# Two transformer layers: conv, MLA, FFN, mLSTM, band attention and PEER

A Trainium2 kernel in raw Bass, and a series of changes to it. Each change is traced through the code, then its result is given.

The kernel streams weight blocks through a ring of three slots in `raw`; the scalar engine rounds each block into `wh` and the vector engine writes the remainder into `wl`, so that `three` forms each product from three matmuls. The tensor engine accumulates into the `wk` and `acc` banks, and the scalar and vector engines read the results, apply activations and split them again into high and low parts. Every engine runs its own instruction stream, and counting semaphores order them: `block_used` frees ring slots, and pairs such as `hid_hi` and `hid_lo` mark the two halves of a split. The counts for the norms are computed from the list `NORMS`. Reuse of a buffer by the scalar or vector engine also needs a semaphore wait or an explicit drain; the wait can be on the earlier reader or on a later compute instruction of the same queue, directly or through another engine that has waited for it.

## The inputs

The reference program's inputs, by name, type and shape:

~~~text
x: float32 [1, 256, 1024]
positions: int32 [1, 256]
conv_norm_g: float32 [1, 1024]
conv_w_in: float32 [1, 1024, 3072]
conv_w: float32 [1, 3, 1024]
conv_w_out: float32 [1, 1024, 1024]
conv_ffn_norm_g: float32 [1, 1024]
conv_ffn_w13: float32 [1, 1024, 5632]
conv_ffn_w2: float32 [1, 2816, 1024]
kv_norm_g: float32 [1024]
w_dkv: float32 [1024, 320]
kv_latent_norm_g: float32 [256]
w_ukv: float32 [256, 2048]
mla_norm_g: float32 [1, 1024]
mla_w_dq: float32 [1, 1024, 384]
mla_q_norm_g: float32 [1, 384]
mla_w_uq: float32 [1, 384, 1536]
mla_w_o: float32 [1, 1024, 1024]
mla_ffn_norm_g: float32 [1, 1024]
mla_ffn_w13: float32 [1, 1024, 5632]
mla_ffn_w2: float32 [1, 2816, 1024]
final_norm_g: float32 [1024]
c_2: float32 [1, 1024]
w_ada_2: float32 [1, 1024, 6144]
b_ada_2: float32 [1, 6144]
norm1_g_2: float32 [1, 1024]
w_in_2: float32 [1, 1024, 5640]
conv_w_2: float32 [1, 4, 1024]
conv_b_2: float32 [1, 1024]
b_igate_2: float32 [1, 4]
b_fgate_2: float32 [1, 4]
rel_bias_2: float32 [1, 8, 257]
mlstm_norm_g_2: float32 [1, 512]
w_branch_a_2: float32 [1, 512, 1024]
w_branch_b_2: float32 [1, 512, 1024]
w_out_2: float32 [1, 1024, 1024]
norm2_g_2: float32 [1, 1024]
w_peer_q_2: float32 [1, 1024, 2048]
peer_sub_keys_2: float32 [1, 8, 2, 128, 128]
peer_u_2: float32 [1, 16384, 1024]
peer_v_2: float32 [1, 16384, 1024]
final_g_2: float32 [1024]
~~~

## The kernel

This version passes the check below. Parts that the changes do not touch are left out, as marked.

~~~python
from contextlib import ExitStack
import numpy as np
import concourse.bass as bass
from concourse import mybir
ALU = mybir.AluOpType
ACT = mybir.ActivationFunctionType
F32 = mybir.dt.float32
F32R = mybir.dt.float32r
U32 = mybir.dt.uint32
I32 = mybir.dt.int32
AX = mybir.AxisListType.X
P = 128
T = 256
TB = T // P
D = 1024
DC = D // P
FF = 2816
FT = FF // P
HEADS = 8
NOPE, ROPE = 128, 64
KVR, QR = 256, 384
KC, QC = KVR // P, QR // P
EPS = 1e-6
MLA_SCALE = float(NOPE + ROPE) ** -0.5
CW = 3
CK = 4
AH, AHD = 8, 64
BH, BD = 4, 128
CHUNK, CLIP = 64, 128
PH, NK, TOPK = 8, 128, 16
NEG = -1e30
LOWEST = -3e38
ROUND = 12582912.0
TWO_PI_PARTS = (6.28125, 1.935303211212158203125e-3, 3.9683743166540886e-09)
PI_BELOW = 3.1415925
RING = 3
LEAD = 2
STAGES = [("conv_in", 3 * DC), ("conv_out", DC), ("ffn1", 3 * FT), ("latent", 7), ("uq", 6), ("ukv", 4),
          ("attn_out", DC), ("ffn2", 3 * FT), ("proj", 45), ("branch", DC), ("mix_out", DC),
          ("peer_q", 2 * PH), ("peer", 2 * NK)]
FIRST = {}
BLOCKS = 0
for _name, _count in STAGES:
    FIRST[_name] = BLOCKS
    BLOCKS += _count
NORMS = [("conv", DC, 1), ("ffn1", DC, 1), ("mla", DC, 2), ("qlat", QC, 1), ("kvlat", KC, 1), ("ffn2", DC, 1),
         ("final", DC, 0), ("mix", DC, 1), ("peer", DC, 1), ("final2", DC, 0)]
NORM_NO = {n: i for i, (n, _, _) in enumerate(NORMS)}
GAIN = {}
GAINS = 0
for _name, _count in [("conv", DC), ("ffn1", DC), ("kv", DC), ("mla", DC), ("kvlat", KC), ("qlat", QC), ("ffn2", DC),
                      ("final", DC), ("norm1", DC), ("norm2", DC), ("final2", DC), ("mlstm", BH), ("c", DC),
                      ("b_ada", 6 * DC), ("conv_w", CW * DC), ("conv2_w", CK * 2 * BH), ("conv2_b", 2 * BH),
                      ("inv_freq", 1)]:
    GAIN[_name] = GAINS
    GAINS += _count
def block_no(const, trip=None, per_trip=1):
    return (const, trip, per_trip)
def number(block):
    const, trip, per_trip = block
    return const if trip is None else const + trip * (RING * per_trip)
def lap(block):
    const, trip, per_trip = block
    return const // RING if trip is None else const // RING + trip * per_trip
def after(block, k):
    return (block[0] + k,) + block[1:]
def wait(eng, sem, value):
    if isinstance(value, int) and value <= 0:
        return
    eng.wait_ge(sem, value)
CONST = {}
CONSTS = 0
# ... lines 73 to 76 left out
def build(nc, stream, ada, gains, consts, positions, x_in, band_bias, gate_bias, sub_keys, out):
    with ExitStack() as ctx:
        place = [(nc.sbuf_base + 63) // 64 * 64]
        def sem(name):
            return ctx.enter_context(nc.semaphore(name))
        def sb(name, shape, dt=F32):
            t = nc.alloc_sbuf_tensor_at(name, shape, dt, offset=place[0])
            place[0] += (int(np.prod(shape[1:])) * 4 + 31) // 32 * 32
            assert place[0] <= nc.sbuf_usable_end, (name, place[0])
            return t
# ... lines 87 to 124 left out
        place[0] = shared
        z = sb("z", [P, T + CW - 1])
        gc = sb("gc", [P, T])
        cv = sb("cv", [P, 3, T])
# ... lines 129 to 133 left out
        ang = sb("ang", [P, 8, T])
        lat = sb("lat", [P, KC + QC, T])
        lath = sb("lath", [P, KC + QC, T], F32R)
        latl = sb("latl", [P, KC + QC, T], F32R)
        kpe = sb("kpe", [P, 2, T])
        qn = sb("qn", [P, HEADS, T])
# ... lines 140 to 181 left out
        wk = ctx.enter_context(nc.psum_tensor("wk", [P, 4, 512], F32))
        acc = ctx.enter_context(nc.psum_tensor("acc", [P, 4, 512], F32))
        def acc_tile(j):
            return acc[:, j // 2, (j % 2) * T:(j % 2 + 1) * T]
# ... lines 186 to 194 left out
        rooted = sem("rooted")
        scaled = sem("scaled")
        normed_hi = sem("normed_hi")
        normed = sem("normed")
        gate_copied = sem("gate_copied")
        gated = sem("gated")
        conved = sem("conved")
        conved_hi = sem("conved_hi")
        conved_lo = sem("conved_lo")
        res_add = sem("res_add")
        silu_ready = sem("silu_ready")
        hid_ready = sem("hid_ready")
        hid_hi = sem("hid_hi")
        hid_lo = sem("hid_lo")
        lat_read = sem("lat_read")
        uq_read = sem("uq_read")
        ukv_read = sem("ukv_read")
# ... lines 212 to 273 left out
        def const(name):
            a, b = CONST[name]
            return cst[:, a:b]
        def gain(name, k=0):
            return gv[:, GAIN[name] + k:GAIN[name] + k + 1]
        def squares_before(name):
            return sum(n for _, n, _ in NORMS[:NORM_NO[name]])
        def scaled_before(name):
            return sum(n * max(k, 1) for _, n, k in NORMS[:NORM_NO[name]])
        def normed_before(name):
            return sum(n * k for _, n, k in NORMS[:NORM_NO[name]])
        added = {name: i * DC for i, name in enumerate(["conv_out", "ffn1", "attn_out", "ffn2", "mix_out", "peer"])}
        def attention_base(kind):
            return 0 if kind == "latent" else HEADS
        block = ctx.enter_context(nc.Block())
        CONST_LOADS = 4
        @block.sync
        def _(sp):
# ... lines 292 to 298 left out
            for n in range(BLOCKS // RING * RING, BLOCKS):
                sp.wait_ge(lo_ready, n - RING + 1)
                sp.dma_start(raw[:, n % RING], stream[n]).then_inc(raw_in[n % RING], 16)
            sp.wait_ge(scaled, scaled_before("final2") + DC)
            sp.dma_start(out, sq[:]).then_inc(out_sent, 16)
            sp.wait_ge(out_sent, 16)
# ... lines 305 to 307 left out
            def load(n):
                part, k = divmod(n, DC)
                pool.dma_start(ada_w[:, n % 2], ada[k * P:(k + 1) * P, part * D:(part + 1) * D]).then_inc(ada_in[n % 2], 16)
# ... lines 311 to 333 left out
        def _(pe):
            def three(out_ap, a_hi, a_lo, b_hi, b_lo, start, stop, skip=False):
                pe.matmul(out_ap, a_hi, b_hi, start=start, stop=False, skip_group_check=skip)
                pe.matmul(out_ap, a_hi, b_lo, start=False, stop=False, skip_group_check=skip)
                return pe.matmul(out_ap, a_lo, b_hi, start=False, stop=stop, skip_group_check=skip)
            def ready(blk):
                pe.wait_ge(lo_ready, number(blk) + 1)
            def piece(w, blk, lo, hi):
                return w[:, blk[0] % RING, lo:hi]
            def features(blk, bank, ah, al, first_wait=None):
                ready(blk)
                for c in range(DC):
                    if first_wait is not None:
                        pe.wait_ge(normed, first_wait + c + 1)
                    mm = three(wk[:, bank, 0:T], piece(wh, blk, c * P, c * P + P), piece(wl, blk, c * P, c * P + P),
                               ah[:, c], al[:, c], c == 0, c == DC - 1)
                mm.then_inc(block_used, 1)
            def tokens(blk, bank, ah, al, n, first_wait=None):
                ready(blk)
                if first_wait is not None:
                    pe.wait_ge(normed, first_wait + DC)
                for b in range(TB):
                    for c in range(DC):
                        mm = three(wk[:, bank, b * P:b * P + n], ah[:, c, b * P:(b + 1) * P], al[:, c, b * P:(b + 1) * P],
                                   piece(wh, blk, c * P, c * P + n), piece(wl, blk, c * P, c * P + n), c == 0, c == DC - 1)
                mm.then_inc(block_used, 1)
            def norm_sums(name):
                n = NORMS[NORM_NO[name]][1]
                base = squares_before(name)
                for c in range(n):
                    pe.wait_ge(squares, base + c + 1)
                    mm = pe.matmul(wk[:, 3, 0:T], const("ones"), sq[:, c], start=c == 0, stop=c == n - 1)
                mm.then_inc(summed, 1)
            pe.wait_ge(const_in, 16 * CONST_LOADS)
            norm_sums("conv")
            def conv_tile(c, blk, first):
                wait(pe, gate_copied, c)
                features(blk, 0, xh, xl, normed_before("conv") if first else None)
                wait(pe, gated, c)
                features(after(blk, 1), 1, xh, xl)
                wait(pe, conved, c)
                features(after(blk, 2), 2, xh, xl)
# ... lines 376 to 378 left out
            def add_out(stage, ah, al, done, count):
                for c in range(DC):
                    blk = block_no(FIRST[stage] + c)
                    if c == 0:
                        pe.wait_ge(done, count)
                    wait(pe, res_add, added[stage] + c - 2 if c >= RING else 0)
                    features(blk, blk[0] % RING, ah, al)
            add_out("conv_out", yh, yl, conved_lo, DC)
            def ffn(stage, norm, turn):
                first = FIRST[stage]
                base = turn * FT
                def w2(blk, j, start, stop):
                    ready(blk)
                    pe.wait_ge(hid_lo, base + j + 1)
                    for o in range(DC):
                        mm = three(acc_tile(o), piece(wh, blk, o * P, o * P + P), piece(wl, blk, o * P, o * P + P),
                                   hidh[:], hidl[:], start and o % 2 == 0, stop, skip=True)
                    mm.then_inc(block_used, 1)
# ... lines 397 to 400 left out
                def triple(j, blk, start):
                    pe.wait_ge(silu_ready, base + j)
                    features(blk, b0, xh, xl)
                    pe.wait_ge(hid_ready, base + j)
                    features(after(blk, 1), (b0 + 1) % RING, xh, xl)
                    w2(after(blk, 2), j - 1, start, False)
# ... lines 407 to 413 left out
            for k in range(7):
                blk = block_no(FIRST["latent"] + k)
                wait(pe, lat_read, k - 2)
                if k == 0:
                    features(blk, blk[0] % RING, xh, xl, base)
# ... lines 419 to 425 left out
            norm_sums("kvlat")
            pe.wait_ge(normed, normed_before("qlat") + QC)
            for k in range(6):
                blk = block_no(FIRST["uq"] + k)
                wait(pe, uq_read, k - 2)
                ready(blk)
                for t in range(2):
                    for c in range(QC):
                        at = (t * QC + c) * P
                        mm = three(wk[:, k % RING, t * T:(t + 1) * T], piece(wh, blk, at, at + P), piece(wl, blk, at, at + P),
                                   lath[:, KC + c], latl[:, KC + c], c == 0, c == QC - 1)
                mm.then_inc(block_used, 1)
            pe.wait_ge(normed, normed_before("kvlat") + KC)
            pe.wait_ge(uq_read, 6)
            for k in range(4):
# ... lines 441 to 444 left out
                if k < 2:
                    for t in range(4):
                        for c in range(KC):
                            at = c * 512 + t * P
                            mm = three(wk[:, b + t // 2, (t % 2) * T:(t % 2 + 1) * T], piece(wh, blk, at, at + P),
                                       piece(wl, blk, at, at + P), lath[:, c], latl[:, c], c == 0, c == KC - 1)
                else:
                    for t in range(TB):
                        for c in range(KC):
                            mm = three(wk[:, b + t], lath[:, c, t * P:(t + 1) * P], latl[:, c, t * P:(t + 1) * P],
                                       piece(wh, blk, c * 512, c * 512 + 512), piece(wl, blk, c * 512, c * 512 + 512),
                                       c == 0, c == KC - 1)
                mm.then_inc(block_used, 1)
            def attention(kind):
# ... lines 459 to 476 left out
                def turn(i):
                    n = h0 + i
                    wait(pe, pt_ready, n - 1)
                    for b in range(TB):
                        pe.wait_ge(probs, TB * n + b + 1)
                        for k in range(b + 1):
                            at = (b + k) * P
                            mm = pe.transpose(acc[:, n % 2, at:at + P], pr[:, b, k * P:(k + 1) * P], const("ident"))
                    mm.then_inc(turned, 1)
# ... lines 486 to 515 left out
            add_out("attn_out", yh, yl, mixed_lo, HEADS)
            ffn("ffn2", "ffn2", 1)
            norm_sums("final")
            pe.wait_ge(ada_added, 6 * (DC - 1))
# ... lines 520 to 524 left out
            pe.wait_ge(mod_ready, 1)
            base = normed_before("mix")
            for k in range(45):
                blk = block_no(FIRST["proj"] + k)
# ... lines 529 to 533 left out
                if k == 0:
                    tokens(blk, bank, xh, xl, 2 * BH, base)
                elif 9 <= k < 17:
                    tokens(blk, bank, xh, xl, P)
# ... lines 538 to 572 left out
            pe.wait_ge(mixed_lo, HEADS + AH // 2)
            pe.wait_ge(m_lo, BH)
            for k in range(DC):
                blk = block_no(FIRST["branch"] + k)
# ... lines 577 to 583 left out
                mm.then_inc(block_used, 1)
            add_out("mix_out", xh, xl, branch_lo, DC)
            norm_sums("peer")
            base = normed_before("peer")
            for k in range(2 * PH):
                blk = block_no(FIRST["peer_q"] + k)
                wait(pe, qp_ready, k - 2)
                features(blk, blk[0] % RING, xh, xl, base if k == 0 else None)
            pe.wait_ge(qp_ready, 2 * PH)
            pe.wait_ge(band_in, 48)
# ... lines 594 to 606 left out
            def gate_group(g, par, first):
                pe.wait_ge(hot_ready, g + 1)
                wait(pe, gates_kept, g - 1 if not first else 0)
                for j in range(4):
                    mm = pe.matmul(wk[:, par, j * P:(j + 1) * P], hot[:, par, 1, j], hot[:, par, 0, j], start=True, stop=True)
                mm.then_inc(hot_used, 1)
# ... lines 613 to 615 left out
                for par in range(2):
                    gate_group(i * 2 + par, par, False)
            p0 = FIRST["peer"]
            def experts_in(blk, bank):
                features(blk, bank, xh, xl)
            def experts_out(blk, i, k, start, stop):
                ready(blk)
                pe.wait_ge(w_lo, i + 1)
                for o in range(DC):
                    mm = three(acc_tile(o), piece(wh, blk, o * P, o * P + P), piece(wl, blk, o * P, o * P + P),
                               ph[:, k], pl[:, k], start and o % 2 == 0, stop, skip=True)
                mm.then_inc(block_used, 1)
            pe.wait_ge(gates_kept, T // 4)
            experts_in(block_no(p0), 0)
            def pair(i, k, blk, start):
                wait(pe, act_ready, i)
                experts_in(blk, (k + 1) % RING)
                experts_out(after(blk, 1), i, k, start, False)
            pair(0, 0, block_no(p0 + 1), True)
            with pe.Fori(0, (NK - 2) // RING) as t:
                for k in range(RING):
                    pair(t * RING + (1 + k), (1 + k) % RING, block_no(p0 + 3 + 2 * k, t, 2), False)
            experts_out(block_no(p0 + 2 * NK - 1), NK - 1, (NK - 1) % RING, False, True)
            norm_sums("final2")
        @block.scalar
        def _(sc_e):
            def hi(blk):
                n = number(blk)
                sc_e.wait_ge(raw_in[blk[0] % RING], (lap(blk) + 1) * 16)
                wait(sc_e, block_used, n - (RING - 1))
                nc.scalar.activation(wh[:, blk[0] % RING], raw[:, blk[0] % RING], ACT.Copy).then_inc(hi_ready, 1)
            def ahead(blk):
                if blk[1] is None and blk[0] + LEAD >= BLOCKS:
                    return
                hi(after(blk, LEAD))
            def used(blk):
                sc_e.wait_ge(block_used, number(blk) + 1)
            def norm(name, src, src_sem=None, src_base=0, splits=(), sources=None):
                n = NORMS[NORM_NO[name]][1]
                sc0 = scaled_before(name)
                wait(sc_e, normed, normed_before(name))
                for c in range(n):
                    if src_sem is not None:
# ... lines 659 to 663 left out
                for s, (dst, off, b) in enumerate(splits):
                    for c in range(n):
                        sc_e.wait_ge(scaled, sc0 + s * n + c + 1)
                        if b is None:
                            ins = nc.scalar.activation(dst[:, off + c], sq[:, c], ACT.Copy)
# ... lines 669 to 682 left out
            hi(block_no(1))
            norm("conv", h, splits=[(xh, 0, None)])
            def conv_tile(c, blk):
                ahead(blk)
                used(blk)
                wait(sc_e, gated, c)
                nc.scalar.activation(gc[:], wk[:, 0, 0:T], ACT.Copy).then_inc(gate_copied, 1)
                ahead(after(blk, 1))
                ahead(after(blk, 2))
                sc_e.wait_ge(conved, c + 1)
                dst = yh[:, c] if isinstance(c, int) else yh[:, bass.ds(c, 1)].rearrange("p a t -> p (a t)")
                nc.scalar.activation(dst, cv[:, 2], ACT.Copy).then_inc(conved_hi, 1)
# ... lines 695 to 699 left out
            def ffn(stage, norm_name, turn, res):
                first = FIRST[stage]
                base = turn * FT
                b0 = first % RING
                norm(norm_name, h, res_add, res, splits=[(xh, 0, None)])
                def silu(blk, j):
                    used(blk)
                    wait(sc_e, hid_ready, base + j)
                    nc.scalar.activation(sg[:], wk[:, b0, 0:T], ACT.Silu).then_inc(silu_ready, 1)
                def split_hid(j, used_before):
                    sc_e.wait_ge(hid_ready, base + j + 1)
                    sc_e.wait_ge(block_used, used_before)
                    nc.scalar.activation(hidh[:], hid[:], ACT.Copy).then_inc(hid_hi, 1)
# ... lines 713 to 715 left out
                def triple(j, blk):
                    ahead(blk)
                    split_hid(j - 1, number(blk))
                    silu(blk, j)
                    ahead(after(blk, 1))
                    ahead(after(blk, 2))
# ... lines 722 to 726 left out
                ahead(last)
            ffn("ffn1", "ffn1", 0, 0)
            norm("mla", h, res_add, DC, splits=[(xh, 0, None), (yh, 0, None)])
            for k in range(7):
                ahead(block_no(FIRST["latent"] + k))
            norm("qlat", lat[:, KC:], lat_read, 4, splits=[(lath, KC, None)])
            norm("kvlat", lat, splits=[(lath, 0, None)])
            for k in range(6):
                ahead(block_no(FIRST["uq"] + k))
# ... lines 736 to 763 left out
            for c in range(DC):
                ahead(block_no(FIRST["attn_out"] + c))
            ffn("ffn2", "ffn2", 1, 2 * DC)
            norm("final", h, res_add, 3 * DC)
            norm("mix", h, scaled, scaled_before("final"), splits=[(xh, 0, 0)])
            for k in range(45):
                blk = block_no(FIRST["proj"] + k)
# ... lines 771 to 837 left out
            def gate_group(g, par):
                sc_e.wait_ge(hot_used, g + 1)
                tok = gates[:, bass.ds(g * 4, 4)].rearrange("p t k -> p (t k)")
                nc.scalar.activation(tok, wk[:, par], ACT.Copy).then_inc(gates_kept, 1)
# ... lines 842 to 845 left out
            def activate(blk, i, bank):
                used(blk)
                wait(sc_e, w_ready, i)
                nc.scalar.activation(act[:], wk[:, bank, 0:T], ACT.Gelu_apprx_tanh).then_inc(act_ready, 1)
            ahead(block_no(p0))
            activate(block_no(p0), 0, 0)
            def pair(i, k, blk):
                sc_e.wait_ge(w_ready, i + 1)
                wait(sc_e, block_used, number(blk) - 4)
                nc.scalar.activation(ph[:, k], w32[:], ACT.Copy).then_inc(w_hi, 1)
                ahead(blk)
                activate(blk, i + 1, (k + 1) % RING)
                ahead(after(blk, 1))
# ... lines 859 to 868 left out
        def _(dve):
            v = nc.vector
            done = [0]
            def chain(ins):
                done[0] += 1
                ins.then_inc(step, 1)
                dve.wait_ge(step, done[0])
            def lo(blk):
                s = blk[0] % RING
                dve.wait_ge(hi_ready, number(blk) + 1)
                v.tensor_tensor(wl[:, s], raw[:, s], wh[:, s].bitcast(F32), ALU.subtract).then_inc(lo_ready, 1)
            def ahead(blk):
                if blk[1] is None and blk[0] + LEAD >= BLOCKS:
                    return
                lo(after(blk, LEAD))
            def used(blk):
                dve.wait_ge(block_used, number(blk) + 1)
            def norm(name, src, splits=(), dst=None):
                n = NORMS[NORM_NO[name]][1]
                sc0, hi0 = scaled_before(name), normed_before(name)
                dve.wait_ge(rooted, NORM_NO[name] + 1)
                wait(dve, scaled, sc0)
                wait(dve, normed, hi0)
                chain(v.reciprocal(rs[:], sd[:]))
                def scale(g, c, to):
                    v.scalar_tensor_tensor(out=to, in0=src[:, c], scalar=g(c), in1=rs[:], op0=ALU.mult,
                                           op1=ALU.mult).then_inc(scaled, 1)
                if dst is not None:
                    for c in range(n):
                        scale(dst[0], c, dst[1][:, c])
                    return
                for s, (g, th, tl, off, shift) in enumerate(splits):
                    def rest(c):
                        dve.wait_ge(normed_hi, hi0 + s * n + c + 1)
                        a, b = sq[:, c], th[:, off + c].bitcast(F32)
                        if shift is None:
                            ins = v.tensor_tensor(tl[:, off + c], a, b, ALU.subtract)
                        else:
                            ins = v.scalar_tensor_tensor(out=tl[:, off + c], in0=a, in1=b, op0=ALU.add, op1=ALU.subtract,
                                                         scalar=mod[:, shift * DC + c:shift * DC + c + 1])
                        ins.then_inc(normed, 1)
                    for c in range(n):
                        if s > 0:
                            dve.wait_ge(normed, hi0 + (s - 1) * n + c + 1)
                        scale(g, c, sq[:, c])
                        if c >= 1:
                            rest(c - 1)
                    rest(n - 1)
            def gain_of(name):
                return lambda c: gain(name, c)
            def columns(t, base=0):
                return lambda c: t[:, base + c:base + c + 1]
            v.memset(cols[:, 0:1], EPS).then_inc(set_up, 1)
            v.memset(cols[:, 1:2], float(np.pi / 2)).then_inc(set_up, 1)
            v.memset(cols[:, 2:3], 0.0).then_inc(set_up, 1)
            v.memset(cols[:, 3:4], 1.0).then_inc(set_up, 1)
            v.memset(z[:, 0:CW - 1], 0.0).then_inc(set_up, 1)
            dve.wait_ge(set_up, 5)
            dve.wait_ge(const_in, 16 * CONST_LOADS)
# ... lines 928 to 935 left out
            v.scalar_tensor_tensor(out=ang[:, 4], in0=ang[:, 3], scalar=-1.0, in1=ang[:, 3], op0=ALU.mult, op1=ALU.max
                                   ).then_inc(angles, 1)
            lo(block_no(0))
            lo(block_no(1))
            norm("conv", h, splits=[(gain_of("conv"), xh, xl, 0, None)])
            def conv_tile(c, blk):
                def at(t, k=0, width=1):
                    return t[:, bass.ds(c * width + k, 1)] if not isinstance(c, int) else \
                        t[:, c * width + k:c * width + k + 1]
                w0 = GAIN["conv_w"]
                taps = gv[:, w0:w0 + CW * DC]
                base = c * (CW + 1)
                ahead(blk)
                used(after(blk, 1))
                dve.wait_ge(gate_copied, c + 1)
                wait(dve, conv_step, c * CW)
                wait(dve, conved_lo, c)
                v.tensor_tensor(z[:, CW - 1:], gc[:], wk[:, 1, 0:T], ALU.mult).then_inc(gated, 1)
                ahead(after(blk, 1))
                dve.wait_ge(gated, c + 1)
                v.tensor_scalar(cv[:, 0], z[:, 0:T], at(taps, 0, CW), None, ALU.mult).then_inc(conv_step, 1)
                dve.wait_ge(conv_step, c * CW + 1)
                v.scalar_tensor_tensor(out=cv[:, 1], in0=z[:, 1:T + 1], scalar=at(taps, 1, CW), in1=cv[:, 0],
                                       op0=ALU.mult, op1=ALU.add).then_inc(conv_step, 1)
                dve.wait_ge(conv_step, c * CW + 2)
                v.scalar_tensor_tensor(out=cv[:, 0], in0=z[:, 2:T + 2], scalar=at(taps, 2, CW), in1=cv[:, 1],
                                       op0=ALU.mult, op1=ALU.add).then_inc(conv_step, 1)
                ahead(after(blk, 2))
                dve.wait_ge(conv_step, c * CW + 3)
                used(after(blk, 2))
                v.tensor_tensor(cv[:, 2], cv[:, 0], wk[:, 2, 0:T], ALU.mult).then_inc(conved, 1)
                dve.wait_ge(conved_hi, c + 1)
                tile = (lambda t: t[:, c]) if isinstance(c, int) else \
                    (lambda t: t[:, bass.ds(c, 1)].rearrange("p a t -> p (a t)"))
                v.tensor_tensor(tile(yl), cv[:, 2], tile(yh).bitcast(F32), ALU.subtract).then_inc(conved_lo, 1)
            conv_tile(0, block_no(0))
            with dve.Fori(1, DC) as c:
                conv_tile(c, block_no(0, c))
            def add_out(stage, factor=None):
                for c in range(DC):
                    blk = block_no(FIRST[stage] + c)
                    ahead(blk)
                    used(blk)
                    src = wk[:, blk[0] % RING, 0:T]
                    if factor is None:
                        ins = v.tensor_tensor(h[:, c], h[:, c], src, ALU.add)
                    else:
                        ins = v.scalar_tensor_tensor(out=h[:, c], in0=src, scalar=factor(c), in1=h[:, c], op0=ALU.mult,
                                                     op1=ALU.add)
                    ins.then_inc(res_add, 1)
            add_out("conv_out")
            def ffn(stage, norm_name, turn):
                first = FIRST[stage]
                base = turn * FT
                b0 = first % RING
                norm(norm_name, h, splits=[(gain_of(norm_name), xh, xl, 0, None)])
                def product(blk, j):
                    used(blk)
                    dve.wait_ge(silu_ready, base + j + 1)
                    wait(dve, hid_lo, base + j)
                    v.tensor_tensor(hid[:], sg[:], wk[:, (b0 + 1) % RING, 0:T], ALU.mult).then_inc(hid_ready, 1)
                def rest(j):
                    dve.wait_ge(hid_hi, base + j + 1)
                    v.tensor_tensor(hidl[:], hid[:], hidh[:].bitcast(F32), ALU.subtract).then_inc(hid_lo, 1)
                ahead(block_no(first))
                ahead(block_no(first + 1))
                product(block_no(first + 1), 0)
                def triple(j, blk):
                    ahead(blk)
                    rest(j - 1)
                    ahead(after(blk, 1))
                    product(after(blk, 1), j)
                    ahead(after(blk, 2))
                triple(1, block_no(first + 2))
                with dve.Fori(2, FT) as j:
# ... lines 1011 to 1015 left out
                for c in range(DC):
                    v.tensor_tensor(h[:, c], h[:, c], acc_tile(c), ALU.add).then_inc(res_add, 1)
            ffn("ffn1", "ffn1", 0)
            norm("mla", h, splits=[(gain_of("kv"), xh, xl, 0, None), (gain_of("mla"), yh, yl, 0, None)])
            dve.wait_ge(trig, 2)
            for k in range(7):
# ... lines 1022 to 1025 left out
                if k < 2:
                    v.tensor_copy(lat[:, k], wk[:, b, 0:T]).then_inc(lat_read, 1)
                elif k == 3:
                    x1, x2 = wk[:, (b - 1) % RING, 0:T], wk[:, b, 0:T]
# ... lines 1030 to 1034 left out
                    chain(v.tensor_tensor(rt[:, 1, T:2 * T], x1, sin, ALU.mult))
                    v.tensor_tensor(kpe[:, 0], rt[:, 1, 0:T], rt[:, 0, 0:T], ALU.subtract).then_inc(lat_read, 1)
                    v.tensor_tensor(kpe[:, 1], rt[:, 1, T:2 * T], rt[:, 0, T:2 * T], ALU.add).then_inc(lat_read, 1)
                elif k > 3:
                    v.tensor_copy(lat[:, KC + k - 4], wk[:, b, 0:T]).then_inc(lat_read, 1)
            norm("qlat", lat[:, KC:], splits=[(gain_of("qlat"), lath, latl, KC, None)])
            norm("kvlat", lat, splits=[(gain_of("kvlat"), lath, latl, 0, None)])
            for k in range(6):
                blk = block_no(FIRST["uq"] + k)
                ahead(blk)
                used(blk)
                b = k % RING
                if k < 4:
                    v.tensor_copy(qn[:, 2 * k:2 * k + 2], wk[:, b].rearrange("p (a t) -> p a t", a=2)).then_inc(uq_read, 1)
                elif k == 5:
                    x1 = wk[:, (b - 1) % RING].rearrange("p (a t) -> p a t", a=2)
                    x2 = wk[:, b].rearrange("p (a t) -> p a t", a=2)
                    dve.wait_ge(lat_read, 7)
                    for s in range(2):
                        cos, sin = ang[:, 6], ang[:, 7]
                        v.tensor_tensor(rt[:, 0, 0:T], x2[:, s], sin, ALU.mult).then_inc(step, 1)
                        v.tensor_tensor(rt[:, 0, T:2 * T], x2[:, s], cos, ALU.mult).then_inc(step, 1)
                        v.tensor_tensor(rt[:, 1, 0:T], x1[:, s], cos, ALU.mult).then_inc(step, 1)
                        done[0] += 3
                        chain(v.tensor_tensor(rt[:, 1, T:2 * T], x1[:, s], sin, ALU.mult))
                        v.tensor_tensor(qpe[:, 0, s], rt[:, 1, 0:T], rt[:, 0, 0:T], ALU.subtract).then_inc(step, 1)
                        done[0] += 1
                        ins = v.tensor_tensor(qpe[:, 1, s], rt[:, 1, T:2 * T], rt[:, 0, T:2 * T], ALU.add)
                        chain(ins)
                    v.engine_nop().then_inc(uq_read, 2)
            for k in range(4):
                blk = block_no(FIRST["ukv"] + k)
                ahead(blk)
# ... lines 1068 to 1091 left out
                def divide(i, b):
                    n = (b + 1) * P
                    s = TB * i + b
                    dve.wait_ge(expd, TB * (h0 + i) + b + 1)
                    chain(v.reciprocal(stat[:, 2, s:s + 1], stat[:, 1, s:s + 1]))
                    v.tensor_scalar(pr[:, b, 0:n], pr[:, b, 0:n], stat[:, 2, s:s + 1], None, ALU.mult).then_inc(probs, 1)
# ... lines 1098 to 1114 left out
            add_out("attn_out")
            ffn("ffn2", "ffn2", 1)
            norm("final", h, dst=(gain_of("final"), h))
            dve.wait_ge(mod_summed, 1)
# ... lines 1119 to 1185 left out
                    dve.wait_ge(weighted, unit + 1)
                    chain(v.scalar_tensor_tensor(out=col(3), in0=col(2), scalar=-1.0, in1=col(2), op0=ALU.mult, op1=ALU.max))
                    chain(v.tensor_scalar(col(3), col(3), col(1), None, ALU.max))
                    chain(v.reciprocal(col(6), col(3)))
                    dve.wait_ge(m_mixed, unit + 1)
                    v.tensor_scalar(hb[:, b, i], wk[:, 3, 0:P], col(6), None, ALU.mult).then_inc(m_out, 1)
            dve.wait_ge(m_root, 1)
            chain(v.reciprocal(ms[:, 7], ms[:, 5]))
            for i in range(BH):
                for b in range(TB):
                    unit = TB * i + b
                    chain(v.tensor_scalar(hb[:, b, i], hb[:, b, i], ms[:, 7, unit:unit + 1], None, ALU.mult))
            v.engine_nop().then_inc(m_normed, 1)
            for i in range(BH):
                dve.wait_ge(m_turned, i + 1)
                wait(dve, m_lo, i - 1)
                wait(dve, m_hi, i - 1)
                v.scalar_tensor_tensor(out=uc[:, i % 2], in0=wk[:, 2 * (i % 2), 0:T], scalar=gain("mlstm", i), in1=ob[:, i],
                                       op0=ALU.mult, op1=ALU.mult).then_inc(m_gated, 1)
                dve.wait_ge(m_hi, i + 1)
                v.tensor_tensor(yl[:, 4 + i], uc[:, i % 2], yh[:, 4 + i].bitcast(F32), ALU.subtract).then_inc(m_lo, 1)
            attention("band")
            for k in range(DC):
                blk = block_no(FIRST["branch"] + k)
                ahead(blk)
                used(blk)
                b = 2 * (k % 2)
                v.tensor_tensor(uc[:, 0], ga[:, k], wk[:, b, 0:T], ALU.mult).then_inc(step, 1)
                done[0] += 1
                chain(v.tensor_tensor(uc[:, 1], gb[:, k], wk[:, b + 1, 0:T], ALU.mult))
                wait(dve, branch_lo, k)
                v.tensor_tensor(uc[:, 2], uc[:, 0], uc[:, 1], ALU.add).then_inc(branch_sum, 1)
                dve.wait_ge(branch_hi, k + 1)
                v.tensor_tensor(xl[:, k], uc[:, 2], xh[:, k].bitcast(F32), ALU.subtract).then_inc(branch_lo, 1)
            add_out("mix_out", columns(mod, 2 * DC))
            norm("peer", h, splits=[(columns(modg[:, 1]), xh, xl, 0, 3)])
            for k in range(2 * PH):
                ahead(block_no(FIRST["peer_q"] + k))
            def top16(values, spare, out_v, out_i, last_sem=None):
                chain(v.max(out_v[:, 0:8], values))
                v.max_index(out_i[:, 0:8], out_v[:, 0:8], values).then_inc(step, 1)
                done[0] += 1
                chain(v.match_replace(spare, out_v[:, 0:8], values, LOWEST))
                chain(v.max(out_v[:, 8:16], spare))
                ins = v.max_index(out_i[:, 8:16], out_v[:, 8:16], spare)
                if last_sem is None:
                    chain(ins)
                else:
                    ins.then_inc(last_sem, 1)
            iota16 = const("iota")[:, 0:TOPK]
            def spread(ap, dims):
                for d in range(3):
                    if d not in dims:
                        ap = ap.unsqueeze(d + 1)
                return ap.to_broadcast([P, PH, TOPK, TOPK])
# ... lines 1241 to 1273 left out
            def one_hot(g, par, first):
                wait(dve, hot_used, g - 1 if not first else 0)
                for j in range(4):
                    def column(s):
                        return i_t[:, s, bass.ds(g * 4 + j, 1)]
                    v.tensor_scalar(hot[:, par, 0, j], const("iota"), column(0), column(2), ALU.is_equal, ALU.mult)
                    ins = v.tensor_scalar(hot[:, par, 1, j], const("iota"), column(1), None, ALU.is_equal)
                ins.then_inc(hot_ready, 1)
            one_hot(0, 0, True)
            one_hot(1, 1, True)
            with dve.Fori(1, T // 8) as i:
                for par in range(2):
                    one_hot(i * 2 + par, par, False)
            p0 = FIRST["peer"]
            dve.wait_ge(gates_kept, T // 4)
            def weigh(i):
                dve.wait_ge(act_ready, i + 1)
                wait(dve, w_lo, i)
                wait(dve, w_hi, i)
                g = gates[:, :, bass.ds(i, 1)].rearrange("p t a -> p (t a)")
                v.tensor_tensor(w32[:], act[:], g, ALU.mult).then_inc(w_ready, 1)
            def rest(i, k):
                dve.wait_ge(w_hi, i + 1)
                v.tensor_tensor(pl[:, k], w32[:], ph[:, k].bitcast(F32), ALU.subtract).then_inc(w_lo, 1)
            ahead(block_no(p0))
            weigh(0)
            def pair(i, k, blk):
                rest(i, k)
                ahead(blk)
                weigh(i + 1)
                ahead(after(blk, 1))
            pair(0, 0, block_no(p0 + 1))
            with dve.Fori(0, (NK - 2) // RING - 1) as t:
# ... lines 1307 to 1316 left out
def pieces(w):
    k, n = w.shape
    return w.reshape(k // P, P, n // P, P).transpose(2, 1, 0, 3).reshape(n // P, P, (k // P) * P)
def padded(w, width):
    return np.concatenate([w, np.zeros(w.shape[:2] + (width - w.shape[2],), np.float32)], axis=2)
def kernel(x, positions, conv_norm_g, conv_w_in, conv_w, conv_w_out, conv_ffn_norm_g, conv_ffn_w13, conv_ffn_w2,
# ... lines 1323 to 1333 left out
    def ffn(w13, w2):
        gu = pieces(f(w13)[0]).reshape(2, FT, P, 1024)
        o = f(w2)[0].reshape(FT, P, D)
        order = [gu[0, 0], gu[1, 0]]
        for j in range(1, FT):
            order += [gu[0, j], gu[1, j], o[j - 1]]
        return np.stack(order + [o[FT - 1]])
# ... lines 1341 to 1346 left out
    uq = np.concatenate([uq[:, :, :NOPE].reshape(QR, -1), uq[:, :, NOPE:NOPE + half].reshape(QR, -1),
                         uq[:, :, NOPE + half:].reshape(QR, -1)], axis=1)
    uq = pieces(uq).reshape(6, 2, P, QC * P).transpose(0, 2, 1, 3).reshape(6, P, 2 * QC * P)
    blocks.append(padded(uq, 1024))
    ukv = f(w_ukv).reshape(KC, P, HEADS, 2, NOPE)
    ukv = ukv.transpose(3, 2, 1, 0, 4).reshape(2, 2, 4, P, KC, NOPE)
    blocks.append(ukv.transpose(0, 1, 3, 4, 2, 5).reshape(4, P, 1024))
    blocks.append(pieces(f(mla_w_o)[0]))
# ... lines 1355 to 1370 left out
    def column(a):
        return f(a).reshape(-1, P).T
    inv_freq = (np.float32(10000.0) ** (-np.arange(0, ROPE, 2, dtype=np.float32) / np.float32(ROPE))).astype(np.float32)
    gains = np.concatenate(
        [column(a) for a in (conv_norm_g, conv_ffn_norm_g, kv_norm_g, mla_norm_g, kv_latent_norm_g, mla_q_norm_g,
                             mla_ffn_norm_g, final_norm_g, norm1_g_2, norm2_g_2, final_g_2, mlstm_norm_g_2, c_2, b_ada_2)]
        + [f(conv_w)[0].reshape(CW, DC, P).transpose(2, 1, 0).reshape(P, -1),
           f(conv_w_2)[0].reshape(CK, 2 * BH, P).transpose(2, 1, 0).reshape(P, -1), column(conv_b_2),
           np.tile(inv_freq, 4)[:, None]], axis=1).astype(np.float32)
# ... lines 1380 to 1383 left out
    consts = np.concatenate([np.eye(P), np.tile(i, (P, 1)), tri, zero, tri, np.ones((P, P)),
# ... lines 1385 to 1390 left out
    gate_bias = np.tile(np.concatenate([f(b_igate_2)[0], f(b_fgate_2)[0]])[None], (P, 1))
# ... lines 1392 to 1397 left out
    aps = {n: nc.dram_tensor(n, a.shape, mybir.dt.from_np(a.dtype), kind="ExternalInput").ap() for n, a in arrays.items()}
    aps["positions"] = aps["positions"][0]
    out = nc.dram_tensor("out", (P, DC, T), F32, kind="ExternalOutput").ap()
# ... lines 1401 to 1404 left out
~~~

## The check

Each version is built for the chip and then run in the instruction-level simulator with its race detector on. The run must end, and the outputs must be finite and agree with the reference within bounds. A version can fail by a data race (a PSUM bank conflict among them), a semaphore race, a deadlock, NaN or inf, wrong values, a read of memory that it has not written, or a refusal by the build. The simulator fills memory that was never written with NaN and refuses most reads of bytes that still belong to an earlier tile.

## Change 1, to the kernel above

~~~diff
--- before.py
+++ after.py
@@ -628,7 +628,7 @@
             pe.wait_ge(gates_kept, T // 4)
             experts_in(block_no(p0), 0)
             def pair(i, k, blk, start):
-                wait(pe, act_ready, i)
+                wait(pe, act_ready, i - 1)
                 experts_in(blk, (k + 1) % RING)
                 experts_out(after(blk, 1), i, k, start, False)
             pair(0, 0, block_no(p0 + 1), True)
@@ -887,8 +887,6 @@
                 n = NORMS[NORM_NO[name]][1]
                 sc0, hi0 = scaled_before(name), normed_before(name)
                 dve.wait_ge(rooted, NORM_NO[name] + 1)
-                wait(dve, scaled, sc0)
-                wait(dve, normed, hi0)
                 chain(v.reciprocal(rs[:], sd[:]))
                 def scale(g, c, to):
                     v.scalar_tensor_tensor(out=to, in0=src[:, c], scalar=g(c), in1=rs[:], op0=ALU.mult,
~~~

The change lowers the tensor engine's `act_ready` wait in `pair` to `i - 1`, and removes the vector engine's waits on `scaled` and `normed` at the head of `norm`. Two things are to be checked: whether the `rooted` wait orders the reciprocal into `rs` after every earlier `scale` reading `rs`, and whether `activate` has read the `wk` bank `experts_in` overwrites once `act_ready` reaches `i - 1`.

In a norm with `splits`, each `scale(g, c, sq[:, c])` reads `rs` and increments `scaled`. The vector engine issues `rest(c)` behind `dve.wait_ge(normed_hi, hi0 + s * n + c + 1)`, and the scalar copy it awaits follows `sc_e.wait_ge(scaled, sc0 + s * n + c + 1)`. By its last `rest`, the vector engine has seen every `scale` of that norm finished. `final` has no splits, but the scalar engine's `norm("mix", h, scaled, scaled_before("final"), ...)` takes `scaled` as its source semaphore over eight tiles, so the root for `mix` follows all eight. For `sq`, `wait(sc_e, normed, normed_before(name))` heads the scalar norm, ahead of the root. The reciprocal is ordered.

`pair(i, k, ...)` has `k` equal to `i % 3`, so `experts_in` writes bank `(i + 1) % 3`, last held by expert `i - 2`. `activate` adds one per expert, so `act_ready` at `i - 1` counts experts 0 to `i - 2`. Pairs 0 and 1 find no earlier expert in banks 1 and 2, and `pe.wait_ge(gates_kept, T // 4)` covers the gate copies.

Verdict: it passes the check.

Result: the version passed the check.

## Change 2, to the kernel above

~~~diff
--- before.py
+++ after.py
@@ -628,7 +628,7 @@
             pe.wait_ge(gates_kept, T // 4)
             experts_in(block_no(p0), 0)
             def pair(i, k, blk, start):
-                wait(pe, act_ready, i)
+                wait(pe, act_ready, i - 1)
                 experts_in(blk, (k + 1) % RING)
                 experts_out(after(blk, 1), i, k, start, False)
             pair(0, 0, block_no(p0 + 1), True)
@@ -1049,7 +1049,6 @@
                 elif k == 5:
                     x1 = wk[:, (b - 1) % RING].rearrange("p (a t) -> p a t", a=2)
                     x2 = wk[:, b].rearrange("p (a t) -> p a t", a=2)
-                    dve.wait_ge(lat_read, 7)
                     for s in range(2):
                         cos, sin = ang[:, 6], ang[:, 7]
                         v.tensor_tensor(rt[:, 0, 0:T], x2[:, s], sin, ALU.mult).then_inc(step, 1)
~~~

The change lowers the tensor engine's `act_ready` wait in `pair` to `i - 1`, and removes the vector engine's `lat_read` wait before the query rotation. Two things are to be checked: whether the instructions writing `kpe` have read `rt` before the query rotation rewrites it, and whether `act_ready` at `i - 1` shows that `activate` has read the `wk` bank `experts_in` overwrites.

The two instructions that write `kpe` read `rt` in the latent loop at `k == 3`. Behind them the vector engine issues the copies for `k` = 4 to 6, `norm("qlat", ...)`, `norm("kvlat", ...)` and only then the query rotation. Each norm contains `chain(v.reciprocal(rs[:], sd[:]))`, which waits on `step` until that reciprocal has finished. The reciprocal stands behind both `kpe` instructions in a strict FIFO queue, so both have read `rt`. `norm("kvlat", ...)` also waits for `normed` at 32 + 3 = 35, and the 35th increment comes from a `qlat` `rest` behind the same two readers. The first write of the rotation is therefore ordered, and `chain(ins)` at the end of `s` = 0 covers `s` = 1.

In `pair`, take `i` = 3 with `k` = 0. `experts_in` writes bank 1, last filled for expert 1. The wait asks for `act_ready` at 2, which counts `activate` for experts 0 and 1. In general bank `(i + 1) % 3` belonged to expert `i - 2`, the last one counted at `i - 1`.

Verdict: it passes the check.

Result: the version passed the check.

## Change 3, on top of change 2

~~~diff
--- before.py
+++ after.py
@@ -992,7 +992,6 @@
                 def product(blk, j):
                     used(blk)
                     dve.wait_ge(silu_ready, base + j + 1)
-                    wait(dve, hid_lo, base + j)
                     v.tensor_tensor(hid[:], sg[:], wk[:, (b0 + 1) % RING, 0:T], ALU.mult).then_inc(hid_ready, 1)
                 def rest(j):
                     dve.wait_ge(hid_hi, base + j + 1)
~~~

The change removes the vector engine's wait on `hid_lo` ahead of the multiply in `product` that writes `hid`. Two things are to be checked: whether the subtract in `rest(j - 1)` has read `hid` before `product` for `j` rewrites it, and whether the scalar engine's copy from `hid` to `hidh` in `split_hid` is ordered before that same write by the waits that remain.

In `triple(1, ...)` the vector engine issues `rest(0)`, whose subtract reads `hid` and increments `hid_lo`, then the `lo` of `ahead(after(blk, 1))`, then `product(after(blk, 1), 1)`, whose multiply writes `hid`. That multiply now waits for its own block through `used(blk)` and for `silu_ready` at 2. `silu` for 1 waits for its gate block and for `hid_ready` at 1, which shows only that `product` for 0 has finished, ahead of `rest(0)` in the queue. The tensor engine does wait for `hid_lo` at 1, but in `w2`, after both `features` calls whose blocks are awaited here. No remaining wait reaches the subtract, so the write of `hid` races its read.

The scalar read is covered: `rest(0)` waits for `hid_hi` at 1, raised by the copy from `hid` to `hidh`, and `product` stands behind that wait. The Trainium skill's page "PSUM — Partial Sum Buffer" calls the vector queue strict FIFO, so a chip would likely stream the subtract's input first, though the page does not say that this makes an overwrite without a wait safe; the rule broken here is the check's.

Verdict: it fails with a data race.

Result: the version failed with a data race.

~~~text
RaceCondition: Single-core race (core 0)
WRITE(hid_84) without proper synchronization with prior op READ(hid_84) which is DVE instruction #143, but this WRITE is only synchronized with DVE instructions through #141.
Prior Instruction I-6653 : DVE TensorTensor wait:S[hid_hi]>=1 out=[dt.float32r@hidl_86_set:[[256, 128], [1, 256]]] in=[dt.float32@hid_84_set:[[256, 128], [1, 256]], dt.float32@hidh_85_set:[[256, 128], [1, 256]]] op=AluOpType.subtract  update:S[hid_lo]++1
Current Instruction I-6658 : DVE TensorTensor wait:S[silu_ready]>=2 out=[dt.float32@hid_84_set:[[256, 128], [1, 256]]] in=[dt.float32@sg_83_set:[[256, 128], [1, 256]], dt.float32@wk_set:[[2048, 128], [1, 256]]] op=AluOpType.mult  update:S[hid_ready]++1
~~~

## Change 4, on top of change 2

~~~diff
--- before.py
+++ after.py
@@ -1049,6 +1049,7 @@
                 elif k == 5:
                     x1 = wk[:, (b - 1) % RING].rearrange("p (a t) -> p a t", a=2)
                     x2 = wk[:, b].rearrange("p (a t) -> p a t", a=2)
+                    dve.wait_ge(lat_read, 7)
                     for s in range(2):
                         cos, sin = ang[:, 6], ang[:, 7]
                         v.tensor_tensor(rt[:, 0, 0:T], x2[:, s], sin, ALU.mult).then_inc(step, 1)
@@ -1197,7 +1198,6 @@
             v.engine_nop().then_inc(m_normed, 1)
             for i in range(BH):
                 dve.wait_ge(m_turned, i + 1)
-                wait(dve, m_lo, i - 1)
                 wait(dve, m_hi, i - 1)
                 v.scalar_tensor_tensor(out=uc[:, i % 2], in0=wk[:, 2 * (i % 2), 0:T], scalar=gain("mlstm", i), in1=ob[:, i],
                                        op0=ALU.mult, op1=ALU.mult).then_inc(m_gated, 1)
~~~

The change restores the `lat_read` wait before the query rotation, and removes the vector engine's `m_lo` wait before the multiply that writes `uc[:, i % 2]`. Two things are to be checked: whether the subtract into `yl` two iterations earlier has read `uc[:, i % 2]` before it is rewritten, and whether `m_hi` at `i - 1` covers the scalar engine's read of that same half.

The halves alternate, so with `BH` = 4 only iterations 2 and 3 rewrite one; for `i` = 0 and 1 `wait` emits nothing. Before the write of `i` = 2, the vector engine has issued the subtract of iteration 0, then the multiply of iteration 1 that brings `m_gated` to 2, then `dve.wait_ge(m_hi, i + 1)` for 2. The second `m_hi` is the scalar copy of what that multiply wrote, whose only signal is `m_gated`. By the Trainium skill's page "PSUM — Partial Sum Buffer" the vector queue is strict FIFO, so once the multiply has finished, the subtract ahead of it has read `uc[:, 0]`. For `i` = 3 the same chain runs through `m_hi` at 3, the multiply of iteration 2 and the subtract of iteration 1.

`m_hi` at `i - 1` is 1 for `i` = 2, the copy out of `uc[:, 0]`, and 2 for `i` = 3, the copy out of `uc[:, 1]`. The restored `lat_read` wait finds 2 + 2 + 3 = 7 increments, all issued earlier.

Verdict: it passes the check.

Result: the version passed the check.
